# A change to a kernel

A Trainium2 kernel in Tile for eight cores. Each change is traced through the code before it is run; then its result is given, and at the end why.

## The inputs

From the reference program:

~~~python
D_MODEL = 1024
BATCH = 1
SEQ = 512
DEPTH = 1
HEAD_DIM = 64
BRANCH_WIDTH = D_MODEL // 2
N_BRANCHES = 4
Q_BLOCK = 128
FOX_HEADS = BRANCH_WIDTH // HEAD_DIM
LRU_BLOCKS = 8
LRU_BLOCK_DIM = BRANCH_WIDTH // LRU_BLOCKS
CONV_WIDTH = 4
LRU_C = 8.0
NSA_HEADS = BRANCH_WIDTH // HEAD_DIM
NSA_KV_HEADS = 2
NSA_GROUP = NSA_HEADS // NSA_KV_HEADS
NSA_KV_WIDTH = NSA_KV_HEADS * HEAD_DIM
CMP_BLOCK = 32
CMP_STRIDE = 16
CMP_HIDDEN = 2 * HEAD_DIM
SLC_BLOCK = 64
SLC_TOPK = 16
SLC_LOCAL = 2
SLC_FORCE_SCORE = 1e6
WINDOW = 512
SG_CHUNK = 128
SG_GROUPS = 8
SG_GROUP_DIM = BRANCH_WIDTH // SG_GROUPS
NORM_EPS = 1e-6
NEG_INF = -1e30
kernel_name = "hybrid_fox_rglru_nsa_sgmlp_block"
~~~

The reference program's inputs, by name, type and shape, before any split over the cores:

~~~text
x: bfloat16 [1, 512, 1024]
norm_g: bfloat16 [1, 1024]
w_in: bfloat16 [1, 1024, 10528]
b_forget: bfloat16 [1, 8]
qn_a: bfloat16 [1, 64]
kn_a: bfloat16 [1, 64]
conv_w: bfloat16 [1, 4, 512]
conv_b: bfloat16 [1, 512]
w_rg_a: bfloat16 [1, 8, 64, 64]
b_rg_a: bfloat16 [1, 512]
w_rg_x: bfloat16 [1, 8, 64, 64]
b_rg_x: bfloat16 [1, 512]
lru_lambda: bfloat16 [1, 512]
qn_c: bfloat16 [1, 64]
kn_c: bfloat16 [1, 64]
cmp_pos: bfloat16 [1, 32, 64]
cmp_k_w1: bfloat16 [1, 2048, 128]
cmp_k_w2: bfloat16 [1, 128, 64]
cmp_v_w1: bfloat16 [1, 2048, 128]
cmp_v_w2: bfloat16 [1, 128, 64]
ln_v_g: bfloat16 [1, 512]
w_spatial: bfloat16 [1, 8, 128, 128]
b_spatial: bfloat16 [1, 8, 128]
w_branch: bfloat16 [1, 4, 512, 1024]
w_out: bfloat16 [1, 1024, 1024]
~~~

## The kernel

This version passes the check below.

~~~python
from concourse import mybir, bass
G = [list(range(8))]
ALL = ("core_a", "core_b", "hbm")
BF = mybir.dt.bfloat16
F32 = mybir.dt.float32
ACT = mybir.ActivationFunctionType
OP = mybir.AluOpType
AX = mybir.AxisListType
EPS = 1e-6
NEG = -1e30
C = dict(qa=0, ka=512, va=1024, fa=1536, ga=1544, xb=2056, gb=2568, qc=3080, kcc=3592, vcc=3720,
         ksc=3848, vsc=3976, kwc=4104, vwc=4232, gate=4360, gc=4384, ud=4896, vd=5408, gd=5920, mg=6432)
def input_shard_spec():
    return {
        "b_forget": (None, ALL),
        "conv_w": (None, None, ALL),
        "conv_b": (None, ALL),
        "w_rg_a": (None, ALL, None, None),
        "b_rg_a": (None, ALL),
        "w_rg_x": (None, ALL, None, None),
        "b_rg_x": (None, ALL),
        "lru_lambda": (None, ALL),
        "ln_v_g": (None, ALL),
        "w_spatial": (None, ALL, None, None),
        "b_spatial": (None, ALL, None),
        "w_branch": (None, None, None, ALL),
    }
def kernel(tc, ins, outs):
    nc = tc.nc
    out = outs[0]
    act = nc.scalar.activation
    V, P, PE = nc.vector, nc.gpsimd, nc.tensor
    LNEXP, EXPTANH, GELU = "natural_log_exp_and_others", "exp_and_others", "gelu_and_others"
    from contextlib import ExitStack
    with ExitStack() as es:
        ET = mybir.EngineType
        first = tc.manual_schedule(engines={ET.Activation, ET.DVE, ET.Pool, ET.PE})
        first.__enter__()
        pool = es.enter_context(tc.sbuf_pool(name="sb", bufs=1))
        rot = es.enter_context(tc.sbuf_pool(name="rot", bufs=2))
        zp = es.enter_context(tc.psum_pool(name="zp", bufs=3))
        sp = es.enter_context(tc.psum_pool(name="sp", bufs=2))
        tp = es.enter_context(tc.psum_pool(name="tp", bufs=2))
        yp = es.enter_context(tc.psum_pool(name="yp", bufs=1))
        def T(shape, dt, name):
            return pool.tile(shape, dt, name=name)
        def Z(name="z"):
            return zp.tile([128, 512], F32, name="z")
        aset = nc.scalar.preload_act_table_set
        xs = T([128, 4, 1024], BF, "xs")
        xv = ins["x"][0].rearrange("(t p) d -> p t d", p=128)
        aset(LNEXP)
        gR = T([8, 128], BF, "gR")
        nc.sync.dma_start(out=gR[:], in_=ins["norm_g"][0].rearrange("(k d) -> k d", d=128))
        for t in range(4):
            nc.sync.dma_start(out=xs[:, t, :], in_=xv[:, t, :])
        pid = nc.sync.partition_id()
        grp = pid // 4
        wv = ins["w_in"][0].rearrange("(k p) c -> p k c", p=128)
        def seg(tile, off, name, idx=None):
            base = C[name]
            src = wv[:, :, base:base + 512] if idx is None else wv[:, :, base:base + 128]
            i = pid if idx is None else idx
            nc.sync.dma_start(out=tile[:, :, off:off + 64], in_=src[:, :, bass.ds(i * 64, 64)])
        wA = T([128, 8, 128], BF, "wA"); seg(wA, 0, "qa"); seg(wA, 64, "qc")
        wB = T([128, 8, 128], BF, "wB"); seg(wB, 0, "ka"); seg(wB, 64, "ud")
        wS = T([128, 8, 384], BF, "wS")
        for o, nm in enumerate(("ksc", "kwc", "kcc", "vcc", "vsc", "vwc")):
            seg(wS, 64 * o, nm, idx=grp)
        wE = T([128, 8, 64], BF, "wE"); seg(wE, 0, "xb")
        wK = T([128, 8, 132], BF, "wK"); seg(wK, 0, "va"); seg(wK, 64, "vd")
        wg32 = T([128, 8, 32], BF, "wg32")
        nc.sync.dma_start(out=wg32[:, :, 0:8], in_=wv[:, :, C["fa"]:C["fa"] + 8])
        nc.sync.dma_start(out=wg32[:, :, 8:32], in_=wv[:, :, C["gate"]:C["gate"] + 24])
        q4 = pid % 4
        wD = T([128, 8, 128], BF, "wD"); seg(wD, 0, "gb"); seg(wD, 64, "gd")
        w1 = T([128, 8, 128], BF, "w1")
        for h, w in enumerate(("cmp_k_w1", "cmp_v_w1")):
            nc.sync.dma_start(out=w1[64 * h:64 * h + 64], in_=ins[w][0].rearrange("(s d) h -> d s h", d=64)[:, bass.ds(q4 * 8, 8), :])
        posT = T([128, 8], BF, "posT")
        for h in range(2):
            nc.sync.dma_start(out=posT[64 * h:64 * h + 64, :], in_=ins["cmp_pos"][0].rearrange("s d -> d s")[:, bass.ds(q4 * 8, 8)])
        wC = T([128, 8, 128], BF, "wC"); seg(wC, 0, "ga"); seg(wC, 64, "gc")
        wM = []
        for n in range(4):
            t = T([128, 8, 128], BF, f"wM{n}")
            b = C["mg"] + n * 1024
            nc.sync.dma_start(out=t[:], in_=wv[:, :, b:b + 1024][:, :, bass.ds(pid * 128, 128)])
            wM.append(t)
        wb = T([128, 4, 4, 128], BF, "wb")
        nc.sync.dma_start(out=wb[:].rearrange("p n j c -> p n (j c)"),
                          in_=ins["w_branch"][0].rearrange("n (p j) c -> p n (j c)", j=4))
        half = pid % 2
        wo = T([128, 8, 512], BF, "wo")
        wov = ins["w_out"][0].rearrange("(k p) c -> p k c", p=128)
        nc.sync.dma_start(out=wo[:], in_=wov[:, :, bass.ds(half * 512, 512)])
        xsl = T([128, 512], BF, "xsl")
        nc.sync.dma_start(out=xsl[:], in_=ins["x"][0][bass.ds((pid // 2) * 128, 128), bass.ds(half * 512, 512)])
        ones1 = T([1, 128], BF, "ones1")
        V.memset(ones1[:], 1.0)
        zer = T([128, 512], BF, "zer")
        V.memset(zer[:], 0.0)
        ident = T([128, 128], BF, "ident")
        P.memset(ident[:], 1.0)
        P.affine_select(out=ident[:], in_=ident[:], pattern=[[-1, 128]], compare_op=OP.is_equal, fill=0.0,
                        base=0, channel_multiplier=1)
        c_eps = T([128, 1], F32, "c_eps")
        V.memset(c_eps[:], EPS)
        c_one = T([128, 1], F32, "c_one")
        V.memset(c_one[:], 1.0)
        c_tiny = T([128, 1], F32, "c_tiny")
        V.memset(c_tiny[:], 1e-35)
        ones3 = T([3, 128], BF, "ones3")
        V.memset(ones3[:], 1.0)
        bones = T([128, 128], BF, "bones")
        P.memset(bones[:], 0.0)
        P.memset(bones[0:64, 0:64], 1.0 / 64)
        P.memset(bones[64:128, 64:128], 1.0 / 64)
        col = lambda ap: ap.rearrange("(p o) -> p o", o=1)
        ld = P.dma_start
        g4 = T([128, 3], BF, "g4")
        ld(out=g4[0:64, 1:2], in_=col(ins["kn_a"][0]))
        ld(out=g4[64:128, 1:2], in_=col(ins["kn_c"][0]))
        ld(out=g4[0:64, 2:3], in_=col(ins["kn_c"][0]))
        ld(out=g4[64:128, 2:3], in_=col(ins["kn_c"][0]))
        ld(out=g4[0:64, 0:1], in_=col(ins["qn_a"][0]))
        ld(out=g4[64:128, 0:1], in_=col(ins["qn_c"][0]))
        gain = T([128, 3], F32, "gain")
        warm = zp.tile([128, 512], F32, name="z")
        for i in range(4):
            PE.matmul(warm[:], lhsT=zer[:, 0:128], rhs=zer[:], start=True, stop=True)
        for i in range(3):
            PE.matmul(warm[:], lhsT=zer[:, 0:128], rhs=zer[:], start=True, stop=True)
        gp = sp.tile([128, 8], BF, name="s")
        PE.transpose(gp[:], gR[:], ident[0:8, 0:8])
        gT = T([128, 8], BF, "gT")
        V.tensor_copy(gT[:], gp[:])
        gTf = T([128, 8], F32, "gTf")
        V.tensor_copy(gTf[:], gp[:])
        xnT = T([128, 8, 512], BF, "xnT")
        ss = T([128, 4], F32, "ss")
        rs = T([128, 4], F32, "rs")
        xn = T([128, 4, 1024], BF, "xn")
        sq = T([128, 4, 1024], BF, "sq")
        zB, zA = warm, Z()
        def ss_act(t):
            act(sq[:, t, :], xs[:, t, :], ACT.Square, accum_out=ss[:, t:t + 1])
        def ss_dve(t):
            V.scalar_tensor_tensor(out=sq[:, t, :], in0=xs[:, t, :], scalar=1.0, in1=xs[:, t, :], op0=OP.mult, op1=OP.mult,
                                   accum_out=ss[:, t:t + 1])
        def rstd(a, b):
            act(rs[:, a:b], ss[:, a:b], ACT.Ln, scale=1.0 / 1024, bias=c_eps[:])
            act(rs[:, a:b], rs[:, a:b], ACT.Exp, scale=-0.5)
        def scale(t):
            V.tensor_scalar_mul(xn[:, t, :], xs[:, t, :], rs[:, t:t + 1])
        def warmup(n, m=128):
            for _ in range(n):
                PE.matmul(dummy[:, 0:m], lhsT=zer[:, 0:128], rhs=zer[:, 0:m], start=True, stop=True)
        xps = {}
        def trans(t):
            xp = tp.tile([128, 8, 128], BF, name="pT")
            for k in range(8):
                PE.transpose(xp[:, k, :], xn[:, t, k * 128:(k + 1) * 128], ident[:])
            xps[t] = xp
        def xcopy(t):
            V.tensor_tensor(out=xnT[:, :, t * 128:(t + 1) * 128], in0=xps[t][:], in1=gT[:].unsqueeze(2).to_broadcast([128, 8, 128]),
                            op=OP.mult)
        def baf(t):
            for ps, w, lo in ((zA, wA, 0), (zB, wB, 0)):
                for k in range(8):
                    PE.matmul(ps[lo:, 128 * t:128 * t + 128], lhsT=w[:, k, :], rhs=xnT[:, k, 128 * t:128 * t + 128],
                              start=(k == 0), stop=(k == 7), skip_group_check=True)
        dummy = sp.tile([128, 512], F32, name="s")
        def xcopy_act(t, ks):
            for k in ks:
                act(xnT[:, k, t * 128:(t + 1) * 128], xps[t][:, k, :], ACT.Copy, scale=gTf[:, k:k + 1])
        ss_act(0)
        rstd(0, 1)
        scale(0)
        ss_dve(2)
        ss_act(1)
        rstd(1, 2)
        warmup(8)
        trans(0)
        scale(1)
        xcopy(0)
        warmup(8)
        trans(1)
        baf(0)
        ss_act(3)
        rstd(2, 4)
        xcopy_act(1, range(8))
        scale(2)
        trans(2)
        scale(3)
        xcopy(2)
        baf(1)
        trans(3)
        baf(2)
        xcopy(3)
        baf(3)
        V.tensor_scalar_mul(gain[:, 0:1], g4[:, 0:1], 0.125)
        V.tensor_copy(gain[:, 1:3], g4[:, 1:3])
        first.__exit__(None, None, None)
        es.enter_context(tc.manual_schedule(engines={ET.Activation, ET.PE, ET.DVE, ET.Pool}))
        maskn = T([128, 128], BF, "maskn")
        P.memset(maskn[:], 0.0)
        P.affine_select(out=maskn[:], in_=maskn[:], pattern=[[-1, 128]], compare_op=OP.is_ge, fill=NEG,
                        base=0, channel_multiplier=1)
        tri = T([128, 512], BF, "tri")
        P.memset(tri[:], 1.0)
        P.affine_select(out=tri[:], in_=tri[:], pattern=[[1, 512]], compare_op=OP.is_ge, fill=0.0,
                        base=0, channel_multiplier=-1)
        bfg = T([128, 1], BF, "bfg")
        ld(out=bfg[:], in_=ins["b_forget"][0:1, 0:1].broadcast_to([128, 1]))
        lam = T([64, 1], BF, "lam")
        ld(out=lam[:], in_=col(ins["lru_lambda"][0]))
        cw = T([64, 5], BF, "cw")
        ld(out=cw[:, 0:4], in_=ins["conv_w"][0].rearrange("j c -> c j"))
        ld(out=cw[:, 4:5], in_=col(ins["conv_b"][0]))
        brg = T([128, 1], BF, "brg")
        ld(out=brg[0:64, :], in_=col(ins["b_rg_a"][0]))
        ld(out=brg[64:128, :], in_=col(ins["b_rg_x"][0]))
        wrg = T([64, 128], BF, "wrg")
        ld(out=wrg[:, 0:64], in_=ins["w_rg_a"][0, 0])
        ld(out=wrg[:, 64:128], in_=ins["w_rg_x"][0, 0])
        w2 = T([128, 128], BF, "w2")
        ld(out=w2[:, 0:64], in_=ins["cmp_k_w2"][0])
        ld(out=w2[:, 64:128], in_=ins["cmp_v_w2"][0])
        wsp = T([128, 128], BF, "wsp")
        ld(out=wsp[:], in_=ins["w_spatial"][0, 0])
        bsp = T([1, 128], BF, "bsp")
        ld(out=bsp[:], in_=ins["b_spatial"][0, 0:1, :])
        lng = T([128, 64], BF, "lng")
        ld(out=lng[:], in_=ins["ln_v_g"][0:1, :].broadcast_to([128, 64]))
        onesr = T([1, 64], BF, "onesr")
        V.memset(onesr[:], 1.0)
        rowm = T([3, 1], F32, "rowm")
        P.memset(rowm[:], 0.0)
        P.affine_select(out=rowm[:], in_=rowm[:], pattern=[[0, 1]], compare_op=OP.not_equal, fill=-1.0,
                        base=-1, channel_multiplier=1)
        cm01 = T([128, 4, 32], F32, "cm01")
        P.memset(cm01[:], 1.0)
        P.affine_select(out=cm01[:], in_=cm01[:], pattern=[[128, 4], [-16, 32]], compare_op=OP.is_ge, fill=0.0,
                        base=-31, channel_multiplier=1)
        cmneg = T([128, 4, 32], F32, "cmneg")
        P.memset(cmneg[:], 0.0)
        P.affine_select(out=cmneg[:], in_=cmneg[:], pattern=[[128, 4], [-16, 32]], compare_op=OP.is_ge, fill=NEG,
                        base=-31, channel_multiplier=1)
        def ztile(w, ps=None):
            ps = Z() if ps is None else ps
            for k in range(8):
                PE.matmul(ps[:], lhsT=w[:, k, :], rhs=xnT[:, k, :], start=(k == 0), stop=(k == 7))
            return ps
        def qk0(ps, lo):
            s2 = rot.tile([128, 512], BF, name="s2", bufs=3)
            act(s2[lo:], ps[lo:], ACT.Square)
            return s2
        def qk1(ps, lo, s2):
            pm = tp.tile([128, 512], F32, name="pT")
            PE.matmul(pm[lo:], lhsT=bones[lo:, lo:], rhs=s2[lo:], start=True, stop=True)
            return ps, pm
        def qk2(z, gi, lo, dst):
            ps, pm = z
            rr = rot.tile([128, 512], F32, name="rr")
            act(rr[lo:], pm[lo:], ACT.Ln, bias=c_eps[lo:])
            act(rr[lo:], rr[lo:], ACT.Exp, scale=-0.5)
            V.scalar_tensor_tensor(out=dst[lo:, :], in0=ps[lo:, :], scalar=gain[lo:, gi:gi + 1], in1=rr[lo:, :],
                                   op0=OP.mult, op1=OP.mult)
        kT = T([128, 512], BF, "kT")
        qT = T([128, 512], BF, "qT")
        pidv = nc.vector.partition_id()
        q4v = pidv % 4
        pidp = nc.gpsimd.partition_id()
        vdz = T([128, 4, 64], F32, "vdz")
        fg = T([128, 4, 4], F32, "fg")
        V.tensor_copy(wK[:, :, 128:132],
                      wg32[:].rearrange("p k (s h) -> p k s h", h=8)[:, :, :, bass.ds(pidv, 1)].rearrange("p k s o -> p k (s o)"))
        xbp = T([64, 515], BF, "xbp")
        V.memset(xbp[:, 0:3], 0.0)
        zgs = T([128, 33 * 16], BF, "zgs")
        V.memset(zgs[:, 512:528], 0.0)
        kcT = T([128, 32], BF, "kcT")
        V.memset(kcT[:], 0.0)
        lk = T([64, 4], F32, "lk")
        cwf = T([64, 5], F32, "cwf")
        bh = T([128, 1], F32, "bh")
        cd = T([64, 4, 64], BF, "cd")
        own = T([128, 8, 128], BF, "own")
        P.tensor_copy(own[:], xnT[:, :, bass.ds(pidp % 4 * 128, 128)])
        zS = sp.tile([128, 512], F32, name="s")
        s1 = qk0(zA, 0)
        for c in range(2):
            for k in range(8):
                PE.matmul(zS[:, 128 * c:128 * c + 128], lhsT=wS[:, k, 128 * c:128 * c + 128], rhs=own[:, k, :],
                          start=(k == 0), stop=(k == 7), skip_group_check=True)
        for k in range(8):
            PE.matmul(zS[:, 256:384], lhsT=own[:, k, :], rhs=wS[:, k, 256:384], start=(k == 0), stop=(k == 7), skip_group_check=True)
        sS = T([128, 128], BF, "sS")
        act(sS[:], zS[:, 0:128], ACT.Square)
        s2b = rot.tile([128, 512], BF, name="s2", bufs=3)
        act(s2b[0:64], zB[0:64], ACT.Square)
        kvm = T([128, 384], BF, "kvm")
        V.tensor_copy(kvm[:, 128:384], zS[:, 128:384])
        pmS = sp.tile([128, 512], F32, name="s")
        PE.matmul(pmS[:, 0:128], lhsT=bones[:], rhs=sS[:], start=True, stop=True)
        z1 = qk1(zA, 0, s1)
        pmB = tp.tile([128, 512], F32, name="pT")
        PE.matmul(pmB[0:64], lhsT=bones[0:64, 0:64], rhs=s2b[0:64], start=True, stop=True)
        rS = T([128, 128], F32, "rS")
        act(rS[:], pmS[:, 0:128], ACT.Ln, bias=c_eps[:])
        act(rS[:], rS[:], ACT.Exp, scale=-0.5)
        V.scalar_tensor_tensor(out=kvm[:, 0:128], in0=zS[:, 0:128], scalar=gain[:, 2:3], in1=rS[:], op0=OP.mult, op1=OP.mult)
        kvall = T([128, 8, 384], BF, "kvall")
        with tc.collective(replica_groups=G, shared_outs=[kvall[:]], sems=1) as cc:
            cc.remote_dma_broadcast_einops(kvall[:], kvm[:], remote_sem=cc.sems[0], repeat="R p f -> S p R f")
            cc.wait_inc(cc.sems[0], 16, acquire=[kvall[:]])
        zE = Z()
        for k in range(8):
            PE.matmul(zE[0:64, :], lhsT=wE[:, k, :], rhs=xnT[:, k, :], start=(k == 0), stop=(k == 7))
        qk2(z1, 0, 0, qT)
        q2T = T([64, 512], BF, "q2T")
        P.tensor_copy(q2T[:], qT[64:128, :])
        rB = rot.tile([128, 512], F32, name="rr")
        act(rB[0:64], pmB[0:64], ACT.Ln, bias=c_eps[0:64])
        act(rB[0:64], rB[0:64], ACT.Exp, scale=-0.5)
        V.tensor_copy(xbp[:, 3:515], zE[0:64, :])
        V.scalar_tensor_tensor(out=kT[0:64, :], in0=zB[0:64, :], scalar=gain[0:64, 1:2], in1=rB[0:64, :], op0=OP.mult, op1=OP.mult)
        V.tensor_scalar_mul(lk[:, 0:1], lam[:], -1.0)
        V.tensor_tensor(out=lk[:, 1:2], in0=lk[:, 0:1], in1=lam[:], op=OP.min)
        V.tensor_copy(cwf[:], cw[:])
        V.tensor_scalar_mul(bh[:], brg[:], 0.5)
        for j in range(4):
            P.tensor_scalar_mul(cd[:, j, :], ident[0:64, 0:64], cwf[:, j:j + 1])
        act(lk[:, 1:2], lk[:, 1:2], ACT.Exp)
        act(lk[:, 1:2], lk[:, 1:2], ACT.Ln, bias=c_one[0:64, :])
        V.scalar_tensor_tensor(out=lk[:, 2:3], in0=lk[:, 0:1], scalar=0.0, in1=lk[:, 1:2], op0=OP.max, op1=OP.add)
        V.tensor_scalar_mul(lk[:, 3:4], lk[:, 2:3], -4.0)
        aset(GELU)
        gu = T([128, 512], BF, "gu")
        act(gu[64:128, :], zB[64:128, :], ACT.Gelu)
        vat = T([128, 4, 64], BF, "vat")
        kb = []
        for h in range(2):
            ps = sp.tile([128, 512], F32, name="s")
            kb.append(ps)
            for t in (2 * h, 2 * h + 1):
                for k in range(8):
                    PE.matmul(ps[:, 132 * (t % 2):132 * (t % 2) + 132], lhsT=xnT[:, k, t * 128:(t + 1) * 128], rhs=wK[:, k, :],
                              start=(k == 0), stop=(k == 7), skip_group_check=True)
            if h == 0:
                cvp = tp.tile([128, 512], F32, name="pT")
                for j in range(4):
                    PE.matmul(cvp[0:64, :], lhsT=cd[:, j, :], rhs=xbp[:, j:j + 512], start=(j == 0), stop=(j == 3))
                xc = T([64, 512], BF, "xc")
                V.tensor_scalar_add(xc[:], cvp[0:64, :], cwf[:, 4:5])
            pv_ = ps[:, 0:264].rearrange("p (t c) -> p t c", t=2)
            V.tensor_copy(vat[:, 2 * h:2 * h + 2, :], pv_[:, :, 0:64])
            V.tensor_copy(vdz[:, 2 * h:2 * h + 2, :], pv_[:, :, 64:128])
            V.tensor_copy(fg[:, 2 * h:2 * h + 2, :], pv_[:, :, 128:132])
        pr = tp.tile([128, 512], F32, name="pT")
        PE.matmul(pr[:], lhsT=wrg[:], rhs=xc[:], start=True, stop=True)
        thr = T([64, 512], F32, "thr")
        thi = T([64, 512], BF, "thi")
        act(thr[:], pr[0:64, :], ACT.Tanh, scale=0.5, bias=bh[0:64, :])
        gv = T([128, 4, 64], F32, "gv")
        act(gv[:], vdz[:], ACT.Gelu)
        gt = T([128, 4, 3], F32, "gt")
        act(gt[:], fg[:, :, 1:4], ACT.Tanh, scale=0.5)
        act(thi[:], pr[64:128, :], ACT.Tanh, scale=0.5, bias=bh[64:128, :])
        tl = T([64, 512], F32, "tl")
        act(tl[:], thr[:], ACT.Tanh, scale=lk[:, 3:4], bias=lk[:, 3:4])
        bst = T([128, 4, 6], F32, "bst")
        for t in range(4):
            V.bn_stats(out=bst[:, t, :], in_=gv[:, t, :])
        bsta = T([128, 8, 24], F32, "bsta")
        with tc.collective(replica_groups=G, shared_outs=[bsta[:]], sems=1) as cc:
            cc.remote_dma_broadcast_einops(bsta[:], bst[:].rearrange("p t s -> p (t s)"), remote_sem=cc.sems[0], repeat="R p f -> S p R f")
            cc.wait_inc(cc.sems[0], 16, acquire=[bsta[:]])
        xf = T([128, 4], F32, "xf")
        V.tensor_scalar_add(xf[:], fg[:, :, 0], bfg[:])
        nx = T([128, 4], F32, "nx")
        V.scalar_tensor_tensor(out=nx[:], in0=xf[:], scalar=-1.0, in1=xf[:], op0=OP.mult, op1=OP.min)
        V.tensor_scalar(gt[:], gt[:], 1.0, 0.5, OP.add, OP.mult)
        def silu_a(w):
            ps = ztile(w)
            th = rot.tile([128, 512], F32, name="th")
            act(th[:], ps[:], ACT.Tanh, scale=0.5)
            return ps, th
        def silu_b(z, name):
            o = T([128, 512], BF, name)
            V.scalar_tensor_tensor(out=o[:], in0=z[1][:], scalar=1.0, in1=z[0][:], op0=OP.add, op1=OP.mult)
            return o
        zD = silu_a(wD)
        ksw = T([128, 4, 128], BF, "ksw")
        vsw = T([128, 4, 128], BF, "vsw")
        mine = kvall[:, bass.ds((pidv // 4) * 4, 4), :]
        V.tensor_copy(zgs[:, 0:512].rearrange("p (r f) -> p r f", r=4), mine[:, :, 128:256])
        tb = T([128, 8, 31], BF, "tb")
        V.tensor_tensor(out=tb[:], in0=zgs[:, bass.ds(q4v * 8, 496)].rearrange("p (j s) -> p s j", s=16)[:, 0:8, :],
                        in1=posT[:].unsqueeze(2).to_broadcast([128, 8, 31]), op=OP.add)
        V.tensor_copy(ksw[:], mine[:, :, 0:128])
        V.scalar_tensor_tensor(out=thi[:], in0=thi[:], scalar=1.0, in1=xc[:], op0=OP.add, op1=OP.mult)
        hk, hv = sp.tile([128, 512], F32, name="s"), sp.tile([128, 512], F32, name="s")
        for s in range(8):
            for (h, a) in ((hk, 0), (hv, 64)):
                PE.matmul(h[:, 0:31], lhsT=w1[a:a + 64, s, :], rhs=tb[a:a + 64, s, :], start=(s == 0), stop=(s == 7))
        hpart = T([128, 2, 31], F32, "hpart")
        V.tensor_copy(hpart[:, 0, :], hk[:, 0:31])
        V.tensor_copy(hpart[:, 1, :], hv[:, 0:31])
        hall = T([128, 8, 62], F32, "hall")
        with tc.collective(replica_groups=G, shared_outs=[hall[:]], sems=1) as cc:
            cc.remote_dma_broadcast_einops(hall[:], hpart[:].rearrange("p a j -> p (a j)"), remote_sem=cc.sems[0], repeat="R p f -> S p R f")
            cc.wait_inc(cc.sems[0], 16, acquire=[hall[:]])
        V.tensor_copy(vsw[:], mine[:, :, 256:384])
        sD = silu_b(zD, "sD")
        gd2 = T([128, 512], BF, "gd2")
        P.tensor_mul(gd2[64:128, :], gu[64:128, :], sD[64:128, :])
        yac_ = yp.tile([128, 512], F32, name="yac_")
        for h in range(2):
            PE.matmul(yac_[64 * h:64 * h + 64, :], lhsT=zer[0:1, 0:64], rhs=zer[0:1, :], start=True, stop=True, skip_group_check=True)
        zC = silu_a(wC)
        steps = [("s", 3), ("w", 3), ("s", 2), ("w", 2), ("s", 1), ("w", 1), ("s", 0), ("w", 0), ("a", 3), ("a", 2), ("a", 1), ("a", 0)]
        kswf = ksw[:].rearrange("p r f -> p (r f)")
        sk = dict(a=(kT[:], qT, 0, vat, 0, None), s=(kswf, q2T, 0, vsw, 0, 1), w=(kswf, qT, 64, vsw, 64, 2))
        S, ST, PB, PT = {}, {}, {}, {}
        def qk(x):
            if x >= 12:
                return
            kind, i = steps[x]
            kt, qt, r0, _, _, g = sk[kind]
            n = 128 * (i + 1)
            s = sp.tile([128, 512], F32, name="s")
            PE.matmul(s[:, n - 128:n], lhsT=ident[:], rhs=maskn[:], start=True, stop=False, skip_group_check=True)
            PE.matmul(s[:, 0:n], lhsT=qt[r0:r0 + 64, 128 * i:n], rhs=kt[r0:r0 + 64, 0:n], start=False, stop=True, skip_group_check=True)
            if g is None:
                PE.matmul(s[:, 0:n], lhsT=ones3[:], rhs=caug[:, 0:n], start=False, stop=True, skip_group_check=True)
            st = rot.tile([128, 4], F32, name="st", bufs=4)
            V.tensor_reduce(out=st[:, 0:1], in_=s[:, 0:n], axis=AX.X, op=OP.max, negate=True)
            S[x], ST[x] = s, st
        def ex(x):
            if x >= 12:
                return
            kind, i = steps[x]
            g = sk[kind][5]
            n = 128 * (i + 1)
            s, st = S[x], ST[x]
            p = rot.tile([128, 512], BF, name="p", bufs=3)
            act(p[:, 0:n], s[:, 0:n], ACT.Exp, bias=st[:, 0:1], accum_out=st[:, 1:2])
            V.reciprocal(st[:, 2:3], st[:, 1:2])
            if g is not None:
                V.tensor_scalar(p[:, 0:n], p[:, 0:n], st[:, 2:3], gt[:, i, g:g + 1], OP.mult, OP.mult)
            else:
                V.tensor_scalar_mul(p[:, 0:n], p[:, 0:n], st[:, 2:3])
            PB[x] = p
        def tr(x):
            i = steps[x][1]
            pp = tp.tile([128, 4, 128], BF, name="pT")
            for j in range(i + 1):
                PE.transpose(pp[:, j, :], PB[x][:, 128 * j:128 * j + 128], ident[:])
            pt = rot.tile([128, 4, 128], BF, name="pt", bufs=3)
            nc.scalar.copy(pt[:, 0:i + 1, :], pp[:, 0:i + 1, :])
            PT[x] = pt
        def pv(x):
            if x < 0:
                return
            kind, i = steps[x]
            _, _, _, vt, v0, _ = sk[kind]
            ro = 0 if kind == "a" else 64
            for j in range(i + 1):
                PE.matmul(yac_[ro:ro + 64, 128 * i:128 * i + 128], lhsT=vt[:, j, v0:v0 + 64], rhs=PT[x][:, j, :],
                          start=False, stop=True, skip_group_check=True)
        def it(x):
            qk(x + 2)
            ex(x + 1)
            tr(x)
            pv(x - 1)
        thm, zm, mm = {}, {}, {}
        def mhalf(n, h):
            if h == 0:
                zm[n] = Z()
            for k in range(4 * h, 4 * h + 4):
                PE.matmul(zm[n][:], lhsT=wM[n][:, k, :], rhs=xnT[:, k, :], start=(k == 0), stop=(k == 7))
        def mtanh(n):
            t = T([128, 512], BF, f"thm{n}")
            act(t[:], zm[n][:], ACT.Tanh, scale=0.5)
            thm[n] = t
        def proj(n):
            ps = Z()
            for j in range(4):
                PE.matmul(ps[:], lhsT=wb[:, n, j, :], rhs=yall[n][:, j, :], start=(j == 0), stop=(j == 3))
            return ps
        def pmul(n, ps):
            m = rot.tile([128, 512], BF, name="m", bufs=4)
            V.scalar_tensor_tensor(out=m[:], in0=thm[n][:], scalar=1.0, in1=ps[:], op0=OP.add, op1=OP.mult)
            mm[n] = m
        yac = T([128, 512], BF, "yac")
        ybd = T([128, 512], BF, "ybd")
        yall = [T([128, 4, 512], BF, f"yall{n}") for n in range(4)]
        def gather(n, src):
            with tc.collective(replica_groups=G, shared_outs=[yall[n][:]], sems=1) as cc:
                cc.remote_dma_broadcast_einops(yall[n][:], src, remote_sem=cc.sems[0], repeat="R (a j) f -> S (R a) j f", sizes={"j": 4})
                cc.wait_inc(cc.sems[0], 16, acquire=[yall[n][:]])
        qk(0)
        qk(1)
        aset(LNEXP)
        act(nx[:], nx[:], ACT.Exp)
        act(nx[:], nx[:], ACT.Ln, bias=c_one[:])
        la = T([64, 512], F32, "la")
        act(la[:], thr[:], ACT.Exp, scale=lk[:, 3:4], bias=lk[:, 3:4])
        a2 = T([64, 512], F32, "a2")
        sC = silu_b(zC, "sC")
        V.scalar_tensor_tensor(out=a2[:], in0=la[:], scalar=-1.0, in1=la[:], op0=OP.mult, op1=OP.mult)
        V.scalar_tensor_tensor(out=a2[:], in0=a2[:], scalar=-1.0, in1=tl[:], op0=OP.add, op1=OP.mult)
        nls = T([128, 4], F32, "nls")
        V.scalar_tensor_tensor(out=nls[:], in0=xf[:], scalar=0.0, in1=nx[:], op0=OP.min, op1=OP.subtract)
        V.tensor_scalar_mul(nls[:], nls[:], -1.0)
        lsw = T([128, 4, 3], BF, "lsw")
        hi = T([128, 4], BF, "hi")
        V.tensor_copy(hi[:], nls[:])
        V.tensor_copy(lsw[:, :, 0:2], hi[:].unsqueeze(2).to_broadcast([128, 4, 2]))
        V.tensor_tensor(out=lsw[:, :, 2], in0=nls[:], in1=hi[:], op=OP.subtract)
        mv = T([128, 4, 2], F32, "mv")
        bst2 = T([128, 4, 48], F32, "bst2")
        V.tensor_copy(bst2[:].rearrange("p t (r s) -> p t r s", s=6), bsta[:].rearrange("p r (t s) -> p t r s", s=6))
        for t in range(4):
            V.bn_aggr(out=mv[:, t, :], in_=bst2[:, t, :])
        ri = T([128, 4], F32, "ri")
        act(ri[:], mv[:, :, 1], ACT.Ln, bias=c_eps[:])
        act(ri[:], ri[:], ACT.Exp, scale=-0.5)
        ex(0)
        mhalf(1, 0)
        hx = T([128, 62], F32, "hx")
        he = T([128, 62], F32, "he")
        V.tensor_reduce(out=hx[:], in_=hall[:, bass.ds((pidv // 4) * 4, 4), :].rearrange("p r f -> p f r"), axis=AX.X, op=OP.add)
        act(he[:], hx[:], ACT.Exp, scale=-1.0)
        V.tensor_scalar_add(he[:], he[:], 1.0)
        V.reciprocal(he[:], he[:])
        hs = T([128, 62], BF, "hs")
        V.tensor_mul(hs[:], hx[:], he[:])
        act(a2[:], a2[:], ACT.Ln, bias=c_tiny[0:64, :])
        act(a2[:], a2[:], ACT.Exp, scale=0.5)
        mhalf(1, 1)
        kc = Z()
        PE.matmul(kc[64:128, 0:31], lhsT=w2[:, 0:64], rhs=hs[:, 0:31], start=True, stop=True, skip_group_check=True)
        vc = Z()
        PE.matmul(vc[0:31, 0:64], lhsT=hs[:, 31:62], rhs=w2[:, 64:128], start=True, stop=True)
        kcz = T([128, 32], F32, "kcz")
        V.tensor_copy(kcz[64:128, 0:31], kc[64:128, 0:31])
        kc2 = T([128, 32], BF, "kc2")
        V.tensor_mul(kc2[64:128, 0:31], kcz[64:128, 0:31], kcz[64:128, 0:31])
        vcs = T([32, 64], BF, "vcs")
        V.tensor_copy(vcs[0:31, :], vc[0:31, 0:64])
        it(0)
        vn = T([128, 4, 64], BF, "vn")
        for t in range(4):
            V.tensor_scalar(gv[:, t, :], gv[:, t, :], mv[:, t, 0:1], ri[:, t:t + 1], OP.subtract, OP.mult)
        V.tensor_tensor(out=vn[:], in0=gv[:], in1=lng[:].unsqueeze(1).to_broadcast([128, 4, 64]), op=OP.mult)
        km = Z()
        PE.matmul(km[64:128, 0:31], lhsT=bones[64:128, 64:128], rhs=kc2[64:128, 0:31], start=True, stop=True)
        mhalf(3, 0)
        cps = Z()
        for j in range(4):
            PE.matmul(cps[0:3, 128 * j:512], lhsT=lsw[:, j, :], rhs=tri[:, 0:512 - 128 * j],
                      start=(j == 0), stop=True, skip_group_check=True)
        kr = T([128, 32], F32, "kr")
        act(kr[64:128, 0:31], km[64:128, 0:31], ACT.Ln, bias=c_eps[64:128])
        act(kr[64:128, 0:31], kr[64:128, 0:31], ACT.Exp, scale=-0.5)
        aset(EXPTANH)
        mtanh(1)
        it(1)
        V.scalar_tensor_tensor(out=kcT[64:128, 0:31], in0=kcz[64:128, 0:31], scalar=gain[64:128, 1:2], in1=kr[64:128, 0:31],
                               op0=OP.mult, op1=OP.mult)
        V.scalar_tensor_tensor(out=a2[:], in0=thi[:], scalar=0.5, in1=a2[:], op0=OP.mult, op1=OP.mult)
        hb = T([64, 512], F32, "hb")
        V.tensor_tensor_scan(out=hb[:], data0=la[:], data1=a2[:], initial=0.0, op0=OP.mult, op1=OP.add)
        mhalf(3, 1)
        chi = T([3, 512], BF, "chi")
        V.tensor_copy(chi[:], cps[0:3, :])
        caug = T([3, 512], BF, "caug")
        V.scalar_tensor_tensor(out=caug[:], in0=chi[:], scalar=rowm[:], in1=cps[0:3, :], op0=OP.mult, op1=OP.add)
        it(2)
        V.scalar_tensor_tensor(out=ybd[0:64, :], in0=hb[:], scalar=0.5, in1=sD[0:64, :], op0=OP.mult, op1=OP.mult)
        gather(1, ybd[0:64, :])
        wtp = tp.tile([128, 128], BF, name="pT")
        PE.transpose(wtp[:], wsp[:], ident[:])
        wT = T([128, 128], BF, "wT")
        V.tensor_tensor(out=wT[:], in0=wtp[:], in1=tri[:, 0:128], op=OP.mult)
        mtanh(3)
        sc = Z()
        for i in range(4):
            PE.matmul(sc[:, 32 * i:32 * i + 32], lhsT=qT[64:128, 128 * i:128 * i + 128], rhs=kcT[64:128, :], start=True, stop=True,
                      skip_group_check=True)
        it(3)
        scm = T([128, 4, 32], F32, "scm")
        cst = T([128, 2, 4], F32, "cst")
        V.tensor_tensor(out=scm[:], in0=sc[:, 0:128].rearrange("p (i c) -> p i c", i=4), in1=cmneg[:], op=OP.add)
        V.tensor_reduce(out=cst[:, 0, :], in_=scm[:], axis=AX.X, op=OP.max)
        V.tensor_tensor(out=scm[:], in0=scm[:], in1=cst[:, 0, :].unsqueeze(2).to_broadcast([128, 4, 32]), op=OP.subtract)
        act(scm[:], scm[:], ACT.Exp)
        mx = Z()
        PE.matmul(mx[64:128, :], lhsT=onesr[:], rhs=bsp[:].unsqueeze(1).to_broadcast([1, 4, 128]), start=True, stop=True, skip_group_check=True)
        for t in range(4):
            PE.matmul(mx[64:128, 128 * t:128 * t + 128], lhsT=vn[:, t, :], rhs=wT[:], start=False, stop=True, skip_group_check=True)
        mhalf(0, 0)
        it(4)
        V.scalar_tensor_tensor(out=ybd[64:128, :], in0=mx[64:128, :], scalar=0.5, in1=gd2[64:128, :], op0=OP.mult, op1=OP.mult)
        gather(3, ybd[64:128, :])
        V.tensor_mul(scm[:], scm[:], cm01[:])
        V.tensor_reduce(out=cst[:, 1, :], in_=scm[:], axis=AX.X, op=OP.add)
        V.tensor_scalar_max(cst[:, 1, :], cst[:, 1, :], 1e-30)
        V.reciprocal(cst[:, 1, :], cst[:, 1, :])
        V.tensor_mul(cst[:, 1, :], cst[:, 1, :], gt[:, :, 0])
        pc = T([128, 4, 32], BF, "pc")
        V.tensor_tensor(out=pc[:], in0=scm[:], in1=cst[:, 1, :].unsqueeze(2).to_broadcast([128, 4, 32]), op=OP.mult)
        mhalf(0, 1)
        it(5)
        pcp = Z()
        pcpb = pcp[:].bitcast(BF)
        for i in range(4):
            PE.transpose(pcpb[0:32, 128 * i:128 * i + 128], pc[:, i, :], ident[:])
        pcT = T([32, 512], BF, "pcT")
        V.tensor_copy(pcT[:], pcpb[0:32, 0:512])
        mtanh(0)
        it(6)
        mhalf(2, 0)
        it(7)
        PE.matmul(yac_[64:128, :], lhsT=vcs[0:31, :], rhs=pcT[0:31, :], start=False, stop=True, skip_group_check=True)
        mhalf(2, 1)
        it(8)
        V.scalar_tensor_tensor(out=yac[64:128, :], in0=yac_[64:128, :], scalar=0.5, in1=sC[64:128, :], op0=OP.mult, op1=OP.mult)
        gather(2, yac[64:128, :])
        p1 = proj(1)
        mtanh(2)
        it(9)
        pmul(1, p1)
        p3 = proj(3)
        it(10)
        pmul(3, p3)
        it(11)
        pv(11)
        V.scalar_tensor_tensor(out=yac[0:64, :], in0=yac_[0:64, :], scalar=0.5, in1=sC[0:64, :], op0=OP.mult, op1=OP.mult)
        gather(0, yac[0:64, :])
        V.tensor_add(mm[1][:], mm[1][:], mm[3][:])
        p2 = proj(2)
        pmul(2, p2)
        V.tensor_add(mm[1][:], mm[1][:], mm[2][:])
        dummy2 = sp.tile([128, 512], F32, name="s")
        def warm2(n):
            for _ in range(n):
                PE.matmul(dummy2[:], lhsT=zer[:, 0:128], rhs=zer[:], start=True, stop=True)
        warm2(4)
        p0 = proj(0)
        pmul(0, p0)
        mfin = T([128, 4, 2, 128], BF, "mfin")
        mr, ma = mm[0][:].rearrange("p (s t) -> p s t", t=128), mm[1][:].rearrange("p (s t) -> p s t", t=128)
        for h in range(2):
            V.tensor_add(mfin[:, :, h, :], ma, mr)
        warm2(12)
        mT = T([128, 8, 128], BF, "mT")
        with tc.collective(replica_groups=G, shared_outs=[mT[:]], sems=1) as cc:
            cc.remote_dma_broadcast_einops(mT[:], mfin[:].rearrange("p s h t -> p (s h) t"), remote_sem=cc.sems[0], rearrange="R p S t -> S p R t")
            cc.wait_inc(cc.sems[0], 16, acquire=[mT[:]])
        fp = Z()
        for k in range(8):
            PE.matmul(fp[:], lhsT=mT[:, k, :], rhs=wo[:, k, :], start=(k == 0), stop=(k == 7))
        fin = T([128, 512], BF, "fin")
        V.scalar_tensor_tensor(out=fin[:], in0=fp[:], scalar=0.5, in1=xsl[:], op0=OP.mult, op1=OP.add)
        fall = T([128, 8, 512], BF, "fall")
        with tc.collective(replica_groups=G, shared_outs=[fall[:]], sems=1) as cc:
            cc.remote_dma_broadcast_einops(fall[:], fin[:], remote_sem=cc.sems[0], repeat="R p f -> S p R f")
            cc.wait_inc(cc.sems[0], 16, acquire=[fall[:]])
        ov = out[0].rearrange("(t p) c -> p t c", p=128)
        fv = fall[:].rearrange("p (t h) c -> p t (h c)", h=2)
        for h in range(2):
            (nc.sync if h else nc.scalar).dma_start(out=ov[:, 2 * h:2 * h + 2, :], in_=fv[:, 2 * h:2 * h + 2, :])
~~~

## The check

Each version is built for the chip and then run in the instruction-level simulator with its race detector on. The run must end, and the outputs must be finite and agree with the reference within bounds. A version can fail by a data race, a semaphore race, a deadlock, NaN or inf, wrong values, a read of memory that it has not written, or a refusal by the build. The simulator fills memory that was never written with NaN and refuses most reads of bytes that still belong to an earlier tile. Tile gives a tile its slot at its first write; tiles of one tag take their slots in the order in which the code first writes them, while other ready work may be reordered; a deadlock over slots is found when the kernel is built. The race detector takes semaphore waits and drains, with what follows from them, as order. Queue order serves between TensorE's matmuls and transposes, except in the row-tile case below; on another engine it does not order a compute instruction's write after an earlier compute instruction's read, whatever the distance. It also counts as data races, when nothing orders them, two engines on one PSUM bank and 32-partition quadrant, reads included; two matmuls from different row tiles of one tiling mode into one bank and quadrant; and two Pool instructions in which different Q7 cores both read or both write the same 16 partitions, the cores being counted from each operand's start partition. A wait on an engine's compute instruction covers its earlier compute instructions. Most reads of SBUF or PSUM bytes last written under another tensor's name are refused, padding included.

## Change 1, to the kernel above

~~~diff
--- before.py
+++ after.py
@@ -81,23 +81,30 @@
         for h in range(2):
             nc.sync.dma_start(out=posT[64 * h:64 * h + 64, :], in_=ins["cmp_pos"][0].rearrange("s d -> d s")[:, bass.ds(q4 * 8, 8)])
         wC = T([128, 8, 128], BF, "wC"); seg(wC, 0, "ga"); seg(wC, 64, "gc")
-        wM = []
-        for n in range(4):
+        wM = {}
+        def load_m(n, gate=True):
             t = T([128, 8, 128], BF, f"wM{n}")
+            if gate:
+                V.memset(t[0:1, 0, 0:1], 0.0)
             b = C["mg"] + n * 1024
             nc.sync.dma_start(out=t[:], in_=wv[:, :, b:b + 1024][:, :, bass.ds(pid * 128, 128)])
-            wM.append(t)
+            wM[n] = t
+        load_m(1, False)
         wb = T([128, 4, 4, 128], BF, "wb")
-        nc.sync.dma_start(out=wb[:].rearrange("p n j c -> p n (j c)"),
-                          in_=ins["w_branch"][0].rearrange("n (p j) c -> p n (j c)", j=4))
+        def load_wb():
+            V.memset(wb[0:1, 0, 0, 0:1], 0.0)
+            nc.sync.dma_start(out=wb[:].rearrange("p n j c -> p n (j c)"),
+                              in_=ins["w_branch"][0].rearrange("n (p j) c -> p n (j c)", j=4))
         half = pid % 2
         wo = T([128, 8, 512], BF, "wo")
-        wov = ins["w_out"][0].rearrange("(k p) c -> p k c", p=128)
-        nc.sync.dma_start(out=wo[:], in_=wov[:, :, bass.ds(half * 512, 512)])
         xsl = T([128, 512], BF, "xsl")
-        nc.sync.dma_start(out=xsl[:], in_=ins["x"][0][bass.ds((pid // 2) * 128, 128), bass.ds(half * 512, 512)])
-        ones1 = T([1, 128], BF, "ones1")
-        V.memset(ones1[:], 1.0)
+        def load_wo():
+            V.memset(wo[0:1, 0, 0:1], 0.0)
+            wov = ins["w_out"][0].rearrange("(k p) c -> p k c", p=128)
+            nc.sync.dma_start(out=wo[:], in_=wov[:, :, bass.ds(half * 512, 512)])
+            nc.sync.dma_start(out=xsl[:], in_=ins["x"][0][bass.ds((pid // 2) * 128, 128), bass.ds(half * 512, 512)])
+        pidv = nc.vector.partition_id()
+        q4v = pidv % 4
         zer = T([128, 512], BF, "zer")
         V.memset(zer[:], 0.0)
         ident = T([128, 128], BF, "ident")
@@ -269,13 +276,8 @@
                                    op0=OP.mult, op1=OP.mult)
         kT = T([128, 512], BF, "kT")
         qT = T([128, 512], BF, "qT")
-        pidv = nc.vector.partition_id()
-        q4v = pidv % 4
-        pidp = nc.gpsimd.partition_id()
         vdz = T([128, 4, 64], F32, "vdz")
         fg = T([128, 4, 4], F32, "fg")
-        V.tensor_copy(wK[:, :, 128:132],
-                      wg32[:].rearrange("p k (s h) -> p k s h", h=8)[:, :, :, bass.ds(pidv, 1)].rearrange("p k s o -> p k (s o)"))
         xbp = T([64, 515], BF, "xbp")
         V.memset(xbp[:, 0:3], 0.0)
         zgs = T([128, 33 * 16], BF, "zgs")
@@ -287,7 +289,7 @@
         bh = T([128, 1], F32, "bh")
         cd = T([64, 4, 64], BF, "cd")
         own = T([128, 8, 128], BF, "own")
-        P.tensor_copy(own[:], xnT[:, :, bass.ds(pidp % 4 * 128, 128)])
+        V.tensor_copy(own[:], xnT[:, :, bass.ds(q4v * 128, 128)])
         zS = sp.tile([128, 512], F32, name="s")
         s1 = qk0(zA, 0)
         for c in range(2):
@@ -337,6 +339,8 @@
         V.scalar_tensor_tensor(out=lk[:, 2:3], in0=lk[:, 0:1], scalar=0.0, in1=lk[:, 1:2], op0=OP.max, op1=OP.add)
         V.tensor_scalar_mul(lk[:, 3:4], lk[:, 2:3], -4.0)
         aset(GELU)
+        V.tensor_copy(wK[:, :, 128:132],
+                      wg32[:].rearrange("p k (s h) -> p k s h", h=8)[:, :, :, bass.ds(pidv, 1)].rearrange("p k s o -> p k (s o)"))
         gu = T([128, 512], BF, "gu")
         act(gu[64:128, :], zB[64:128, :], ACT.Gelu)
         vat = T([128, 4, 64], BF, "vat")
@@ -384,7 +388,7 @@
         V.tensor_scalar(gt[:], gt[:], 1.0, 0.5, OP.add, OP.mult)
         def silu_a(w):
             ps = ztile(w)
-            th = rot.tile([128, 512], F32, name="th")
+            th = rot.tile([128, 512], BF, name="th")
             act(th[:], ps[:], ACT.Tanh, scale=0.5)
             return ps, th
         def silu_b(z, name):
@@ -392,9 +396,12 @@
             V.scalar_tensor_tensor(out=o[:], in0=z[1][:], scalar=1.0, in1=z[0][:], op0=OP.add, op1=OP.mult)
             return o
         zD = silu_a(wD)
+        zC = silu_a(wC)
         ksw = T([128, 4, 128], BF, "ksw")
         vsw = T([128, 4, 128], BF, "vsw")
         mine = kvall[:, bass.ds((pidv // 4) * 4, 4), :]
+        load_m(3)
+        load_m(0)
         V.tensor_copy(zgs[:, 0:512].rearrange("p (r f) -> p r f", r=4), mine[:, :, 128:256])
         tb = T([128, 8, 31], BF, "tb")
         V.tensor_tensor(out=tb[:], in0=zgs[:, bass.ds(q4v * 8, 496)].rearrange("p (j s) -> p s j", s=16)[:, 0:8, :],
@@ -419,7 +426,6 @@
         yac_ = yp.tile([128, 512], F32, name="yac_")
         for h in range(2):
             PE.matmul(yac_[64 * h:64 * h + 64, :], lhsT=zer[0:1, 0:64], rhs=zer[0:1, :], start=True, stop=True, skip_group_check=True)
-        zC = silu_a(wC)
         steps = [("s", 3), ("w", 3), ("s", 2), ("w", 2), ("s", 1), ("w", 1), ("s", 0), ("w", 0), ("a", 3), ("a", 2), ("a", 1), ("a", 0)]
         kswf = ksw[:].rearrange("p r f -> p (r f)")
         sk = dict(a=(kT[:], qT, 0, vat, 0, None), s=(kswf, q2T, 0, vsw, 0, 1), w=(kswf, qT, 64, vsw, 64, 2))
@@ -508,10 +514,7 @@
         act(nx[:], nx[:], ACT.Ln, bias=c_one[:])
         la = T([64, 512], F32, "la")
         act(la[:], thr[:], ACT.Exp, scale=lk[:, 3:4], bias=lk[:, 3:4])
-        a2 = T([64, 512], F32, "a2")
-        sC = silu_b(zC, "sC")
-        V.scalar_tensor_tensor(out=a2[:], in0=la[:], scalar=-1.0, in1=la[:], op0=OP.mult, op1=OP.mult)
-        V.scalar_tensor_tensor(out=a2[:], in0=a2[:], scalar=-1.0, in1=tl[:], op0=OP.add, op1=OP.mult)
+        ex(0)
         nls = T([128, 4], F32, "nls")
         V.scalar_tensor_tensor(out=nls[:], in0=xf[:], scalar=0.0, in1=nx[:], op0=OP.min, op1=OP.subtract)
         V.tensor_scalar_mul(nls[:], nls[:], -1.0)
@@ -520,6 +523,8 @@
         V.tensor_copy(hi[:], nls[:])
         V.tensor_copy(lsw[:, :, 0:2], hi[:].unsqueeze(2).to_broadcast([128, 4, 2]))
         V.tensor_tensor(out=lsw[:, :, 2], in0=nls[:], in1=hi[:], op=OP.subtract)
+        mhalf(1, 0)
+        a2 = T([64, 512], F32, "a2")
         mv = T([128, 4, 2], F32, "mv")
         bst2 = T([128, 4, 48], F32, "bst2")
         V.tensor_copy(bst2[:].rearrange("p t (r s) -> p t r s", s=6), bsta[:].rearrange("p r (t s) -> p t r s", s=6))
@@ -528,52 +533,54 @@
         ri = T([128, 4], F32, "ri")
         act(ri[:], mv[:, :, 1], ACT.Ln, bias=c_eps[:])
         act(ri[:], ri[:], ACT.Exp, scale=-0.5)
-        ex(0)
-        mhalf(1, 0)
+        it(0)
         hx = T([128, 62], F32, "hx")
         he = T([128, 62], F32, "he")
         V.tensor_reduce(out=hx[:], in_=hall[:, bass.ds((pidv // 4) * 4, 4), :].rearrange("p r f -> p f r"), axis=AX.X, op=OP.add)
         act(he[:], hx[:], ACT.Exp, scale=-1.0)
+        V.scalar_tensor_tensor(out=a2[:], in0=la[:], scalar=-1.0, in1=la[:], op0=OP.mult, op1=OP.mult)
+        V.scalar_tensor_tensor(out=a2[:], in0=a2[:], scalar=-1.0, in1=tl[:], op0=OP.add, op1=OP.mult)
         V.tensor_scalar_add(he[:], he[:], 1.0)
         V.reciprocal(he[:], he[:])
         hs = T([128, 62], BF, "hs")
         V.tensor_mul(hs[:], hx[:], he[:])
-        act(a2[:], a2[:], ACT.Ln, bias=c_tiny[0:64, :])
-        act(a2[:], a2[:], ACT.Exp, scale=0.5)
         mhalf(1, 1)
-        kc = Z()
-        PE.matmul(kc[64:128, 0:31], lhsT=w2[:, 0:64], rhs=hs[:, 0:31], start=True, stop=True, skip_group_check=True)
-        vc = Z()
-        PE.matmul(vc[0:31, 0:64], lhsT=hs[:, 31:62], rhs=w2[:, 64:128], start=True, stop=True)
-        kcz = T([128, 32], F32, "kcz")
-        V.tensor_copy(kcz[64:128, 0:31], kc[64:128, 0:31])
-        kc2 = T([128, 32], BF, "kc2")
-        V.tensor_mul(kc2[64:128, 0:31], kcz[64:128, 0:31], kcz[64:128, 0:31])
-        vcs = T([32, 64], BF, "vcs")
-        V.tensor_copy(vcs[0:31, :], vc[0:31, 0:64])
-        it(0)
-        vn = T([128, 4, 64], BF, "vn")
-        for t in range(4):
-            V.tensor_scalar(gv[:, t, :], gv[:, t, :], mv[:, t, 0:1], ri[:, t:t + 1], OP.subtract, OP.mult)
-        V.tensor_tensor(out=vn[:], in0=gv[:], in1=lng[:].unsqueeze(1).to_broadcast([128, 4, 64]), op=OP.mult)
-        km = Z()
-        PE.matmul(km[64:128, 0:31], lhsT=bones[64:128, 64:128], rhs=kc2[64:128, 0:31], start=True, stop=True)
-        mhalf(3, 0)
         cps = Z()
         for j in range(4):
             PE.matmul(cps[0:3, 128 * j:512], lhsT=lsw[:, j, :], rhs=tri[:, 0:512 - 128 * j],
                       start=(j == 0), stop=True, skip_group_check=True)
+        it(1)
+        kcv = Z()
+        PE.matmul(kcv[64:128, 0:31], lhsT=w2[:, 0:64], rhs=hs[:, 0:31], start=True, stop=True, skip_group_check=True)
+        PE.matmul(kcv[0:31, 64:128], lhsT=hs[:, 31:62], rhs=w2[:, 64:128], start=True, stop=True, skip_group_check=True)
+        kcz = T([128, 32], F32, "kcz")
+        V.tensor_copy(kcz[64:128, 0:31], kcv[64:128, 0:31])
+        kc2 = T([128, 32], BF, "kc2")
+        V.tensor_mul(kc2[64:128, 0:31], kcz[64:128, 0:31], kcz[64:128, 0:31])
+        vcs = T([32, 64], BF, "vcs")
+        V.tensor_copy(vcs[0:31, :], kcv[0:31, 64:128])
+        act(a2[:], a2[:], ACT.Ln, bias=c_tiny[0:64, :])
+        act(a2[:], a2[:], ACT.Exp, scale=0.5)
+        mhalf(3, 0)
+        km = Z()
+        PE.matmul(km[64:128, 0:31], lhsT=bones[64:128, 64:128], rhs=kc2[64:128, 0:31], start=True, stop=True)
         kr = T([128, 32], F32, "kr")
         act(kr[64:128, 0:31], km[64:128, 0:31], ACT.Ln, bias=c_eps[64:128])
         act(kr[64:128, 0:31], kr[64:128, 0:31], ACT.Exp, scale=-0.5)
         aset(EXPTANH)
         mtanh(1)
-        it(1)
+        sC = silu_b(zC, "sC")
+        load_m(2)
+        load_wb()
         V.scalar_tensor_tensor(out=kcT[64:128, 0:31], in0=kcz[64:128, 0:31], scalar=gain[64:128, 1:2], in1=kr[64:128, 0:31],
                                op0=OP.mult, op1=OP.mult)
         V.scalar_tensor_tensor(out=a2[:], in0=thi[:], scalar=0.5, in1=a2[:], op0=OP.mult, op1=OP.mult)
         hb = T([64, 512], F32, "hb")
         V.tensor_tensor_scan(out=hb[:], data0=la[:], data1=a2[:], initial=0.0, op0=OP.mult, op1=OP.add)
+        vn = T([128, 4, 64], BF, "vn")
+        for t in range(4):
+            V.tensor_scalar(gv[:, t, :], gv[:, t, :], mv[:, t, 0:1], ri[:, t:t + 1], OP.subtract, OP.mult)
+        V.tensor_tensor(out=vn[:], in0=gv[:], in1=lng[:].unsqueeze(1).to_broadcast([128, 4, 64]), op=OP.mult)
         mhalf(3, 1)
         chi = T([3, 512], BF, "chi")
         V.tensor_copy(chi[:], cps[0:3, :])
@@ -582,6 +589,7 @@
         it(2)
         V.scalar_tensor_tensor(out=ybd[0:64, :], in0=hb[:], scalar=0.5, in1=sD[0:64, :], op0=OP.mult, op1=OP.mult)
         gather(1, ybd[0:64, :])
+        load_wo()
         wtp = tp.tile([128, 128], BF, name="pT")
         PE.transpose(wtp[:], wsp[:], ident[:])
         wT = T([128, 128], BF, "wT")
~~~

### Trace

1. The hunks, in order.
 - Weights: `wM` becomes a dict. `load_m(1, False)` stays early. `load_m(n)`, `load_wb` and `load_wo` write one element by a DVE memset before an SP DMA. `ones1` goes. `pidv`/`q4v` move up.
 - The `wK[:, :, 128:132]` copy moves from before `own` to after `aset(GELU)`.
 - `own` is copied by DVE instead of Pool, with `q4v`.
 - `th` becomes bf16 (rot tag `th`, 2 slots).
 - `zC = silu_a(wC)` moves up to just after `zD`; `load_m(3)` and `load_m(0)` follow `mine`.
 - `sC = silu_b(zC, "sC")` and the first two `a2` ops leave their old place; `ex(0)` and `mhalf(1, 0)` move up, and `it(0)` comes before the `hx` work.
 - `cps` moves before `it(1)`; `kc` and `vc` merge into one tile `kcv` (zp tag `z`); `mhalf(3, 0)` and `km` follow; `sC` now comes after `mtanh(1)`; `load_m(2)` and `load_wb()` follow it; the `vn` block moves down.
 - `load_wo()` comes after `gather(1, ...)`.

2. Weight gating. Is a gated tile read before its load? `load_m(3)` and `load_m(0)` are called before `mhalf(3, 0)` and `mhalf(0, 0)`, `load_m(2)` before `mhalf(2, 0)`, `load_wb()` before `proj(1)`, and `load_wo()` before `fp` and `fin`. `wM[1]` is filled by the early call. The DMA follows the memset as a write after a write on the same bytes, which Tile tracks, and it then covers the whole tile. SP is not in the manual schedule, and the gated DMAs wait for their memsets, which read nothing and keep their place in DVE's order. `ones1` has no other use (`onesr` and `ones3` are separate tiles).

3. `own` on DVE. `V.tensor_copy(own[:], xnT[:, :, bass.ds(q4v * 128, 128)])` has one SBUF input, which is legal. The largest offset is 3*128 = 384, and 384+128 = 512, so it stays in bounds. `pidp` was read only in the replaced line.

4. `wK`. Columns 128..131 are first read by the `rhs=wK[:, k, :]` matmuls in the `for h in range(2)` loop. That loop comes after the copy's new place, so the bytes are written first.

5. Merged tile `kcv`. Does the second `start=True` damage the first result? The first matmul writes partitions 64..94 (quadrant 2), the second partitions 0..30 (quadrant 0). The Trainium skill's PSUM page says `first_mm` clears bits, not data, over the bank and the quadrants written, so the two results stand apart. The readers `kcz` and `vcs` are both on DVE.

6. Tag `s` (2 slots). `qk(0)` and `qk(1)` take both after `hk` and `hv` have been read by `hpart`. `it(0)` calls `qk(2)`, which needs `S[0]` back; `ex(0)` comes before it, and its Exp is the last read of `S[0]`. `it(1)` calls `qk(3)` after `ex(1)` in `it(0)`. No trouble. `caug` is first read by `qk(8)` in `it(6)`, and it is written before `it(2)`.

7. Tag `z` (3 slots). The first writes in code order around the change are `zB` (as `warm`), `zA`, `zE`, `zD`, `zC`, `zm[1]`, `cps`, `kcv`, `zm[3]`, `km`, and so on. The early trips:
 - `zB`, `zA`, `zE` take the three slots.
 - `zD` and `zC` take two of the freed slots: the last read of `zA` is the `qT` op, and `zB` ends with the `kT` op and the Gelu into `gu`. Both precede `zD`.
 - Now live: `zD`, `zC`. `zE` ended with the copy into `xbp`.
 - `zm[1]` at `mhalf(1, 0)` takes the third slot.
 - `cps` takes the slot of `zD`, whose last reader is `sD = silu_b(zD, "sD")`, before `yac_`.

8. At `kcv`, is a slot free? The three held tiles and their last readers:
 - `zC`: `sC = silu_b(zC, "sC")` reads `z[0]`, which is the PSUM tile, and this now stands after `mtanh(1)`.
 - `zm[1]`: `mtanh(1)` on ACT.
 - `cps`: `V.scalar_tensor_tensor(out=caug[:], ..., in1=cps[0:3, :], ...)` on DVE, after `mhalf(3, 1)`.
 All three stand below the `kcv` matmuls in the code. `kcv` is a fourth live tile in a pool with `bufs=3`.

9. Could one of those readers run before `kcv` is written? Engines Activation, PE, DVE and Pool are all inside `tc.manual_schedule(...)`, taken here as keeping each engine's written order.
 - DVE: `V.tensor_copy(kcz[64:128, 0:31], kcv[64:128, 0:31])` precedes both `sC` and `caug`, and it waits for the `kcv` matmul. So neither `zC` nor `cps` can be released.
 - ACT: `act(kr[64:128, 0:31], km[64:128, 0:31], ACT.Ln, ...)` precedes `mtanh(1)`. It needs `km`, whose matmul comes after `kcv` on PE and reads `kc2`, made from `kcz`. So `zm[1]` cannot be released.
 - PE: the `kcv` matmul waits for a slot, and everything after it queues behind.
 Every route to a free slot passes through `kcv` itself: a cycle on each engine order.

10. Does the code before the change show a constant that contradicts this count? There `sC` ran right after `la`, releasing `zC` before `zm[1]`. Then `zm[1]`, `kc` and `vc` filled three slots; `kc` was released by `kcz` and `vc` by `vcs`, both before `km` and `zm[3]` took slots. `cps` then waited only for `km`, read by `kr`, which needs nothing from `cps`. So three slots just sufficed, and the count agrees with a passing version. The merge of `kc` and `vc` saves one slot, while the late `sC` and the early `cps` cost two.

11. Would a freer schedule escape? `sC` needs only `zC` and `th`, so an unpinned DVE could run it earlier. DVE is listed in the manual schedule, so the printed order pins it behind `kcz`. How the builder enforces that order is not printed; this is the only doubt.

12. Remaining places. `th` has two users and two slots. The first two `a2` ops now run after `it(0)` and before the Ln on `a2`. `vn` is written before the `mx` matmuls. `gather(1, ...)` still follows `hb` and `sD`.

13. Weighing. The weight gating, the `own` move, the `wK` move and the merged `kcv` all close. The slot count for tag `z` does not: `zC`, `zm[1]` and `cps` hold all three slots until instructions that queue behind readers of `kcv` or `km`. This holds on every schedule that keeps the written order, and the build looks for slot deadlocks. The forecast is a deadlock at the first write of `kcv`.

Verdict before the run: it deadlocks (chance of passing: 4 in 100).

### Result

The version deadlocked.

~~~text
concourse.bass_interp.DeadlockException: Deadlock detected!
Tile z_750 (needed by I-751, InstMatmult from kernel.py::554) is waiting for a slot of tag 'z' (without tag= or offset=, a tile's tag is its name) of pool 'zp' (bufs=3); all of that tag's slots are held by z_588, z_679, z_725.
If the tiles on a line above must be live at the same time, raise bufs= for their tag or give some of them another tag.
Core 0, ins I-752, InstMatmult from kernel.py::555 deadlocked waiting for instruction I-751, InstMatmult from kernel.py::554 to start in instruction I-752
Core 0, ins I-754, InstTensorCopy from kernel.py::557 deadlocked waiting for instruction I-752, InstMatmult from kernel.py::555 to complete in instruction I-754
Core 0, ins I-754, InstTensorCopy from kernel.py::557 deadlocked waiting for instruction I-751, InstMatmult from kernel.py::554 to complete in instruction I-754
Core 0, ins I-756, InstTensorTensor from kernel.py::559 deadlocked waiting for instruction I-754, InstTensorCopy from kernel.py::557 to complete in instruction I-756
Core 0, ins I-758, InstTensorCopy from kernel.py::561 deadlocked waiting for instruction I-752, InstMatmult from kernel.py::555 to complete in instruction I-758
Core 0, ins I-758, InstTensorCopy from kernel.py::561 deadlocked waiting for instruction I-754, InstTensorCopy from kernel.py::557 to start in instruction I-758
Core 0, ins I-758, InstTensorCopy from kernel.py::561 deadlocked waiting for instruction I-756, InstTensorTensor from kernel.py::559 to start in instruction I-758
Core 0, ins I-762, InstMatmult from kernel.py::489 deadlocked waiting for instruction I-751, InstMatmult from kernel.py::554 to start in instruction I-762
Core 0, ins I-762, InstMatmult from kernel.py::489 deadlocked waiting for instruction I-752, InstMatmult from kernel.py::555 to start in instruction I-762
Core 0, ins I-763, InstMatmult from kernel.py::489 deadlocked waiting for instruction I-751, InstMatmult from /o
~~~

## Trying a fix

Steps 8 and 9 found it: `z_750` is `kcv`, and `z_588`, `z_679`, `z_725` are `zC`, `zm[1]`, `cps`. Freeing `zC` alone would stall `km` behind `zm[1]`, `cps`, `zm[3]`. Therefore both DVE readers, `sC` and `caug`, must precede `kcz`; the new matmul order can stay.

~~~diff
--- before.py
+++ after.py
@@ -551,4 +551,9 @@
                       start=(j == 0), stop=True, skip_group_check=True)
         it(1)
+        sC = silu_b(zC, "sC")
+        chi = T([3, 512], BF, "chi")
+        V.tensor_copy(chi[:], cps[0:3, :])
+        caug = T([3, 512], BF, "caug")
+        V.scalar_tensor_tensor(out=caug[:], in0=chi[:], scalar=rowm[:], in1=cps[0:3, :], op0=OP.mult, op1=OP.add)
         kcv = Z()
         PE.matmul(kcv[64:128, 0:31], lhsT=w2[:, 0:64], rhs=hs[:, 0:31], start=True, stop=True, skip_group_check=True)
@@ -570,5 +575,4 @@
         aset(EXPTANH)
         mtanh(1)
-        sC = silu_b(zC, "sC")
         load_m(2)
         load_wb()
@@ -583,8 +587,4 @@
         V.tensor_tensor(out=vn[:], in0=gv[:], in1=lng[:].unsqueeze(1).to_broadcast([128, 4, 64]), op=OP.mult)
         mhalf(3, 1)
-        chi = T([3, 512], BF, "chi")
-        V.tensor_copy(chi[:], cps[0:3, :])
-        caug = T([3, 512], BF, "caug")
-        V.scalar_tensor_tensor(out=caug[:], in0=chi[:], scalar=rowm[:], in1=cps[0:3, :], op0=OP.mult, op1=OP.add)
         it(2)
         V.scalar_tensor_tensor(out=ybd[0:64, :], in0=hb[:], scalar=0.5, in1=sD[0:64, :], op0=OP.mult, op1=OP.mult)
~~~

With `zm[1]` held throughout, `kcv` and `zm[3]` take the slots of `zC` and `cps`, and `km` takes that of `kcv` once `kcz` and `vcs` have run. `mtanh(1)`, `kr` and `mtanh(3)` then free slots for `sc`, `mx` and `zm[0]`. No tile is added, and `caug` still precedes `qk(8)`. The remaining risk is a fault elsewhere in the large change that the deadlock hid, such as the gated loads or the earlier `pidv`. Chance of passing: 85 in 100.

The patched version passed the check.

The pass confirms that the slot cycle is gone; it was not run on a chip, and it proves neither move alone. It cures the fault. The change keeps its matmul order, but `sC` and `caug` give up their late places on DVE. "must precede `kcz`" is too strong: with `mtanh(1)` left behind `kr`, only one of them must. The other may stand lower, as `caug` could just after `vcs`, provided that it precedes `kcT`, which waits for `kr`.

## Why change 1 failed

The deciding rule comes from the message and the code: a fourth live tile needs a freed slot of three, and with each engine's order kept, a release cannot supply it if it queues behind an instruction that waits, directly or through others, for the waiting tile's first write. Before the change `sC` stood right after `la`, above `zm[1]`, and `cps` was first written after `km`, whose reader `kr` needs nothing from `cps`.

On a chip. The build stops while the instructions are being ordered, so no program exists and nothing reaches a chip.

The trace in hindsight. The forecast was right. Steps 8 and 9 decided it.

Step 10 holds: in the order `km`, `zm[3]`, `cps`, with `zm[1]` held, `km` and `zm[3]` take the two freed slots and `cps` waits for `km`'s release by `kr`. Its total is right as well: three live tiles, less one for the merge, plus two for `zC` and `cps`, make four at `kcv`.

Step 5 is false in "The first matmul writes partitions 64..94 (quadrant 2)": `lhsT=w2[:, 0:64]` has 64 columns, so it writes partitions 64..127 (quadrants 2 and 3) in 31 columns. The second matmul is in quadrant 0, so the step's conclusion stands.

The doubt in step 11 is settled: the build kept the DVE order. The pass of the patched version shows no further fault in the rest of the change.

To carry over. When a change moves the first write or last read of tiles sharing a PSUM tag under a manual schedule, recount the live tiles at each first write, and check that some holder's last reader does not queue behind the new tile's readers or behind anything that waits for them, as `mtanh(1)` does behind `kr`.
